# A change to a kernel

A Trainium2 kernel in raw Bass. Each change is traced through the code before it is run; then its result is given, and at the end why.

## The inputs

From the reference program:

~~~python
D_MODEL = 1024
BATCH = 1
SEQ = 512
DEPTH = 2
DEC_BATCH = 8
DEC_SEQ = 8
PAST_LEN = 2048
PAGE_SIZE = 128
N_HEADS = 16
HEAD_DIM = D_MODEL // N_HEADS
KV_HEADS = 2
GROUP = N_HEADS // KV_HEADS
IDX_HEADS = 8
IDX_DIM = 64
TOPK_MAX = 256
WINDOW = 128
N_BUCKETS = 32
MAX_DISTANCE = 128
D_FF = 2688
RMS_EPS = 1e-6
Q_BLOCK = 128
N_A_LAYERS = (DEPTH + 1) // 2
N_B_LAYERS = DEPTH // 2
QW = N_HEADS * HEAD_DIM
KVW = KV_HEADS * HEAD_DIM
A_SPLITS = (QW, QW + KVW, QW + 2 * KVW, QW + 2 * KVW + IDX_HEADS * IDX_DIM,
            QW + 2 * KVW + IDX_HEADS * IDX_DIM + IDX_DIM)
A_IN = A_SPLITS[-1] + IDX_HEADS
B_SPLITS = (QW, QW + KVW)
B_IN = QW + 2 * KVW
NEG = float(np.finfo(np.float32).min)
kernel_name = 'hybrid_dsa_swa_macaron_step'
_drawn_inputs = setup_inputs
def setup_inputs(seed: int = 0) -> dict:
    key = jax.random.key(seed)
    ks = jax.random.split(key, 18)
    n_pages = PAST_LEN // PAGE_SIZE
    n_pool = (5 * DEC_BATCH * n_pages) // 4
    def nrm(k, shape, scale=1.0):
        return jax.random.normal(k, shape, jnp.float32) * scale
    page_table = jax.random.permutation(ks[5], n_pool)[:DEC_BATCH * n_pages].reshape(DEC_BATCH, n_pages).astype(jnp.int32)
    return {
        'x_prompt': nrm(ks[0], (BATCH, SEQ, D_MODEL)),
        'x_sample': nrm(ks[1], (DEC_BATCH, DEC_SEQ, D_MODEL)),
        'cache_kv': nrm(ks[2], (N_A_LAYERS, n_pool, PAGE_SIZE, 2, KV_HEADS, HEAD_DIM)),
        'cache_idx': nrm(ks[3], (N_A_LAYERS, n_pool, PAGE_SIZE, IDX_DIM)),
        'state_win_kv': nrm(ks[4], (N_B_LAYERS, DEC_BATCH, WINDOW, 2, KV_HEADS, HEAD_DIM)),
        'page_table': page_table,
        'rel_bias': nrm(ks[6], (N_BUCKETS, N_HEADS), 0.5),
        'ffn_norm': 1.0 + nrm(ks[7], (DEPTH, 2, D_MODEL), 0.1),
        'ffn_w_gate': nrm(ks[8], (DEPTH, 2, D_MODEL, D_FF), D_MODEL ** -0.5),
        'ffn_w_up': nrm(ks[9], (DEPTH, 2, D_MODEL, D_FF), D_MODEL ** -0.5),
        'ffn_w_down': nrm(ks[10], (DEPTH, 2, D_FF, D_MODEL), D_FF ** -0.5),
        'mix_norm': 1.0 + nrm(ks[11], (DEPTH, D_MODEL), 0.1),
        'a_w_in': nrm(ks[12], (N_A_LAYERS, D_MODEL, A_IN), D_MODEL ** -0.5),
        'a_w_out': nrm(ks[13], (N_A_LAYERS, QW, D_MODEL), QW ** -0.5),
        'b_w_in': nrm(ks[14], (N_B_LAYERS, D_MODEL, B_IN), D_MODEL ** -0.5),
        'b_w_out': nrm(ks[15], (N_B_LAYERS, QW, D_MODEL), QW ** -0.5),
        'b_sinks': nrm(ks[16], (N_B_LAYERS, N_HEADS)),
        'final_norm': 1.0 + nrm(ks[17], (D_MODEL,), 0.1),
    }
def setup_inputs(seed=0):
    import zlib
    import numpy as np
    out = dict(_drawn_inputs(seed))
    spreads = {}
    factors = {'b_sinks': 5.248}
    for name, (base, spread) in spreads.items():
        noise = np.random.default_rng([zlib.crc32(name.encode()), seed]).standard_normal(out[name].shape)
        drawn = base * np.exp(spread * noise) if base else spread * noise
        out[name] = jnp.asarray(drawn.astype(out[name].dtype))
    for name, factor in factors.items():
        out[name] = (out[name] * factor).astype(out[name].dtype)
    return out
~~~

## The kernel

This version passes the check below. Parts that the changes do not touch are left out, as marked.

~~~python
# ... lines 1 to 3 stand in the diff
import numpy as np
from concourse import mybir
# ... lines 6 to 11 stand in the diff
P = 128
D = 1024
ND = D // P
SEQ = 512
NQT = SEQ // P
NB, NT = 8, 8
NS = NB * NT
# ... lines 19 to 25 left out
HEADS, HD, KVH = 16, 64, 2
GRP = HEADS // KVH
IH, IDIM = 8, 64
# ... lines 29 to 31 left out
KEYS = PAST + NT
NEAR = P + NT
TOPK_P = min(256, SEQ // 4)
TOPK_S = min(256, KEYS // 4)
QW, KVW = HEADS * HD, KVH * HD
# ... lines 37 to 39 left out
TAKEN = -3.0e38
# ... lines 41 to 43 left out
HALVES = 2
SEGK = PAST // HALVES
SEGW = SEGK + NT
RING = 3
DB = NF // RING
GU_CHUNKS, DN_CHUNKS = 2 * NF, ND * RING
A_CHUNKS, B_CHUNKS = 1 + IH // 2 + 2 + GRP, 2 + GRP
def layout():
    at, chunk, acc, event = {}, 0, 0, 1
# ... lines 53 to 56 left out
        at[name] = (chunk, acc, event)
        chunk, acc, event = chunk + chunks, acc + accs, event + events
    return at
class Steps:
    def __init__(self, eng, sem):
        self.eng, self.sem, self.n, self.i, self.per = eng, sem, 0, None, 0
    def mark(self, ins):
        ins.then_inc(self.sem, 1)
        self.n += 1
    def settle(self):
        self.eng.wait_ge(self.sem, self.n if self.i is None else self.i * self.per + self.n)
    def done(self, ins):
        self.mark(ins)
        self.settle()
    def loop(self, i, per):
        self.i, self.per, self.first = i, per, self.n
# ... lines 73 to 75 left out
def mixer_memory(sb, L):
    m = {}
    def mb(c, name, shape, dt=F32):
        m[name] = sb(c, name + L, shape, dt)
    with ExitStack() as c:
# ... lines 81 to 103 left out
        if L == "A":
# ... lines 105 to 125 left out
            with ExitStack() as c2:
                mb(c2, "kv0room", [P, NPG * 2 * KVW])
                mb(c2, "p", [P, 2, KVH, SEQ])
                mb(c2, "pt", [P, KVH, NQT, P])
                mb(c2, "otok", [P, GRP, P])
            mb(c, "kvroom", [P, 2 * NPG * 2 * KVW])
# ... lines 132 to 138 stand in the diff
            mb(c, "qbd", [P, NB, P])
            with ExitStack() as c2:
                mb(c2, "kist", [P, 2, NPG, IDIM])
                mb(c2, "rP", [P, 2, 2, SEQ])
            with ExitStack() as c2:
# ... lines 144 to 157 left out
        else:
# ... lines 159 to 169 left out
                mb(c2, "pts", [P, NB, P])
            mb(c, "striproom", [P, KVH * GRP * 2 * P])
            mb(c, "vT", [P, TOK])
# ... lines 173 to 179 stand in the diff
    return m
def bass_hybrid_step(nc, io):
    at = layout()
    ctx = ExitStack()
    with ctx:
        def sb(c, name, shape, dt=F32):
            return c.enter_context(nc.sbuf_tensor(name, shape, dt))
        def sem(name):
            return ctx.enter_context(nc.semaphore(name))
        X = sb(ctx, "X", [P, ND, TOK])
        with ExitStack() as c:
            ytok = sb(c, "ytok", [P, NTT, D])
# ... lines 192 to 198 stand in the diff
        ident = sb(ctx, "ident", [P, P])
        identb = sb(ctx, "identb", [P, P], BF16)
        ones = sb(ctx, "ones", [P, P])
        gains = sb(ctx, "gains", [P, 7 * ND])
        warm = sb(ctx, "warm", [P, 4])
# ... lines 204 to 217 left out
        mixers = {L: mixer_memory(sb, L) for L in "AB"}
        psum = ctx.enter_context(nc.psum_tensor("psum", [P, 8, SEQ], F32))
        bank = [psum[:, k, :] for k in range(8)]
# ... lines 221 to 243 left out
        dve_step, act_step = sem("dve_step"), sem("act_step")
        both = ("mix_in", "strip_in", "strip_hi", "strip_set", "kvt_ps", "kvt_sb", "vnew_ps", "vnew_sb", "qbd_set", "qk_ps", "nm_set", "p_set",
                "pt_ps", "pt_evac", "pv_ps", "ri_set", "r_ps", "r_set", "o_evac", "ot_evac", "ktS_ps", "ktS_evac", "qkS_ps", "nmS_set",
# ... lines 247 to 253 stand in the diff
        def used(n):
            return n + 1 + RING
        def over(name):
            n = dict(ffn=GU_CHUNKS + DN_CHUNKS, inA=A_CHUNKS, inB=B_CHUNKS, out=ND)
            return used(at[name][0] + n[name if name in n else name[:3]] - 1)
        def gh_base(name):
            return NF * int(name[3]) + 1
        low_slots = [(at["inA"][0] + A_CHUNKS - KVH - 1 + n) % RING for n in range(KVH)]
        def strip_low(L, n):
# ... lines 263 to 268 stand in the diff
        Y_BANKS = (bank[2 * spare], bank[2 * spare + 1], bank[6])
        Y_LAST, Y_SUM = PS[spare], bank[7]
        def token_tile(t):
# ... lines 272 to 276 left out
        def halves(ap):
# ... lines 278 to 287 left out
        def _(sp):
            def chunk(n, i, per, parts):
                s = n % RING
                sp.wait_ge(w_split, n + 1 + per * i)
                for dst, src in parts(WST[s]):
                    sp.dma_start(dst, src).then_inc(stage_in[s], 16)
# ... lines 294 to 407 left out
            for t in range(NQT):
# ... lines 409 to 411 left out
                sp.dma_start(io["y_prompt"][0, t * P:(t + 1) * P, :], ytok[:, t, :]).then_inc(y_out, 16)
        @block.gpsimd
        def _(pool):
# ... lines 415 to 418 left out
            pool.dma_start(identb[:, :], io["c_ident"]).then_inc(identb_in, 16)
            def split(n, i, per, width):
# ... lines 421 to 424 left out
                if i is not None:
                    pool.sem_inc(carried, 1)
                nc.gpsimd.tensor_copy(WSP[s][:, 0, 0:width], WST[s][:, 0:width]).then_inc(w_hi, 1)
                pool.wait_ge(w_hi, n + 1 + k)
                nc.gpsimd.tensor_tensor(WSP[s][:, 1, 0:width], WST[s][:, 0:width],
                                        WSP[s][:, 0, 0:width].bitcast(F32), ALU.subtract).then_inc(w_split, 1)
            def ffn(name):
                n0 = at[name][0]
                with pool.Fori(0, NF // RING) as i:
                    for j in range(2 * RING):
                        split(n0 + j, i, 2 * RING, ND * P)
                with pool.Fori(0, ND) as i:
# ... lines 437 to 458 stand in the diff
            for c in range(B_CHUNKS):
                split(at["inB"][0] + c, None, 0, ND * P)
            for t in range(ND):
                split(at["outB"][0] + t, None, 0, ND * P)
            ffn("ffn3")
        @block.tensor
        def _(pe):
# ... lines 466 to 583 left out
            def prompt_attention(L, m, ms, aend):
                units = [(i, g) for i in range(NQT) for g in range(GRP)]
# ... lines 586 to 588 left out
                def logits(u):
                    i, g = units[u]
                    k0, nk = key_range(L, i)
                    if u > 1:
                        pe.wait_ge(ms["p_set"], 2 * (u - 1))
                    if u > GRP and g == 1:
                        pe.wait_ge(ms["r_set"], 2 * i)
                    masked, w = L == "A" and i > 0, min(nk, 2 * P)
                    if masked:
                        pe.wait_ge(ms["pmask_set"], i)
                        pe.wait_ge(identb_in, 16)
                        for n in range(KVH):
                            mm(PS[u % 2][:, n, 0:nk], identb[:, :], m["pmask"][:, i - 1, 0:nk], start=True, stop=False)
                    if u == 0:
                        pe.wait_ge(ms["strip_set"], KVH)
                    for n in range(KVH):
                        for k, part in enumerate((m["stripH"][:, n], strip_low(L, n))):
                            mm(PS[u % 2][:, n, nk - w:nk], m["identr"][:, :], part[:, g, 2 * P - w:2 * P],
                               start=k == 0 and not masked, stop=False)
                    for n in range(KVH):
                        h = slice(n * HD, (n + 1) * HD)
                        ins = mm(PS[u % 2][:, n, 0:nk], m["qT"][h, g, i * P:(i + 1) * P], m["kT"][h, k0:k0 + nk],
                                 start=False, stop=True)
                    ins.then_inc(ms["qk_ps"], 1)
                def row_scales(i):
                    pe.wait_ge(ms["ri_set"], i + 1)
                    for g in range(GRP):
                        for n in range(KVH):
                            ins = mm(PS[1][n * HD:(n + 1) * HD, g // 4, g % 4 * P:(g % 4 + 1) * P],
# ... lines 618 to 651 stand in the diff
                pe.wait_ge(ms["qbd_set"], 1)
                pe.wait_ge(ms["maskS_set"], 1)
                pe.wait_ge(ms["selb_in"], 16)
                def keys(b, c):
                    pages = KT_TILES[c]
                    pe.wait_ge(ms[f"kv_in{b % KV_SLOTS}{c}"], 16 * len(pages) * (b // KV_SLOTS + 1))
# ... lines 658 to 666 left out
                def logits(b, c):
                    pe.wait_ge(ms["ktS_evac"], KT_GROUPS * b + c + 1)
                    if b:
                        pe.wait_ge(ms["psS_set"], PARTS * (b - 1) + c + 1)
                    q, k0 = m["qbd"][:, b, :], c * SEQ
                    half, s0 = divmod(k0, SEGK)
                    mm(LG[:, k0:k0 + SEQ], m["selb"][:, half, b, :], m["maskS"][:, s0:s0 + SEQ], start=True, stop=False)
                    ins = mm(LG[:, k0:k0 + SEQ], q, m["KT"][:, k0:k0 + SEQ], start=False, stop=True)
                    ins.then_inc(ms["qkS_ps"], 1)
                def new_logits():
# ... lines 677 to 681 left out
                    ins.then_inc(ms["newS_ps"], 1)
# ... lines 683 to 691 left out
                def values(b, k):
                    pe.wait_ge(ms["ptS_evac"], PT_GROUPS * b + k + 1)
                    if k == 0:
                        pe.wait_ge(ms["newS_set"], 1)
                        if b:
                            pe.wait_ge(ms["otS_evac"], b)
                    for j in PT_TILES[k]:
                        for n in range(KVH):
                            h, rows = slice(n * HD, (n + 1) * HD), slice(0, P if j < NPG else NT)
                            v = m[KV_OF[b % KV_SLOTS]][:, j, KVW + n * HD:KVW + (n + 1) * HD] if j < NPG else \
                                m["vnew"][:, b, h]
                            ins = mm(bank[7][h, PV_AT], v, m["pts"][rows, j, h], start=j == 0, stop=j == NPG)
                    if k == PT_GROUPS - 1:
                        ins.then_inc(ms["pvS_ps"], 1)
                def row_scales(b):
                    pe.wait_ge(ms["riS_set"], b + 1)
                    for n in range(KVH):
                        h = slice(n * HD, (n + 1) * HD)
                        ins = mm(bank[7][h, RI_AT], m["riS"][h, b:b + 1].to_broadcast([HD, HD]), ident[h, h], start=True,
                                 stop=True)
                    ins.then_inc(ms["otS_ps"], 1)
# ... lines 713 to 721 left out
                for b in range(NB):
                    more = b + 1 < NB
# ... lines 724 to 917 left out
        def _(act):
            fn = nc.scalar.activation
# ... lines 920 to 938 left out
            def final_update():
# ... lines 940 to 965 left out
                for t in range(DVE_ROWS, NTT):
                    fn(ytok[:, t, 0:D - P], ytok[:, t, 0:D - P], ACT.Copy, scale=rtok[:, t:t + 1]).then_inc(y_act, 1)
# ... lines 968 to 971 left out
                act.dma_start(io["y_sample"].rearrange("b t d -> (b t) d"), ytok[P - NS:P, t, :]).then_inc(y_out, 16)
            def root(e):
                act.wait_ge(var_done, e + 1)
                fn(rstd[:, :], rstd[:, :], ACT.Sqrt).then_inc(sd_done, 1)
            def ffn(name):
                n0, a0, e = at[name]
                root(e - 1)
                with act.Fori(0, NF // RING) as i:
                    for j in range(RING):
                        act.wait_ge(acc_evac, RING + a0 + 2 * j + 1 + 2 * RING * i)
                        fn(gs[:, j % 2, :], gs[:, j % 2, :], ACT.Silu).then_inc(silu_done, 1)
            def copy_rows(m, ms, L):
                for t in range(NTT):
                    w = min(P, TOK - t * P)
                    act.wait_ge(ms["kvt_ps"], t + 1)
                    fn(m["kvtok"][0:w, t, :], bank[6 + t % 2][0:w, 0:2 * KVW], ACT.Copy).then_inc(ms["kvt_sb"], 1)
# ... lines 988 to 993 left out
            def attention_loads(m, ms):
                act.wait_ge(g_out, 32)
                act.dma_start(m["strip"].rearrange("p n g x -> p (n g) x"),
                              bass.AP(tensor=gscr, offset=P - 1, ap=[[SKEW, P], [GW, HEADS], [1, 2 * P]]))\
                    .then_inc(ms["strip_in"], 16)
                for h in range(HEADS):
                    act.dma_start(m["biasS"][h * NT:(h + 1) * NT, :],
                                  bass.AP(tensor=gscr, offset=h * GW + P - 1, ap=[[SKEW, NT], [1, NEAR]]))\
# ... lines 1002 to 1013 stand in the diff
                            .then_inc(ms["p_set"], 1)
                def scales(i):
                    for h in range(2):
# ... lines 1017 to 1021 left out
                def high_parts(i):
                    for h in range(2):
                        act.wait_ge(ms["o_evac"], 2 * i + h + 1)
                        fn(XH[:, 4 * h:4 * h + 4, i * P:(i + 1) * P], m["otok"][:, 4 * h:4 * h + 4, :], ACT.Copy)\
                            .then_inc(ms["oh_set"], 1)
                exps(0)
                for u, (i, g) in enumerate(units):
                    if u + 1 < len(units):
                        exps(u + 1)
                    if L == "A" and i and g == 2:
                        high_parts(i - 1)
                    if L == "B" and g == GRP - 2:
# ... lines 1034 to 1044 stand in the diff
                if L == "A":
                    high_parts(NQT - 1)
            def paged_sample_attention(m, ms):
                def keys(b, c):
# ... lines 1049 to 1053 left out
                def exps(b, c):
# ... lines 1055 to 1059 left out
                    src = sample_logits[:, at_] if c < KT_GROUPS else m["newS"][:, b, :]
                    fn(m["ps"][:, at_], src, ACT.Exp, bias=m["nmS"][:, b:b + 1],
                       accum_out=m["rsP"][:, b, c:c + 1]).then_inc(ms["psS_set"], 1)
# ... lines 1063 to 1072 left out
            def window_sample_attention(m, ms):
                for half in range(2):
                    act.wait_ge(ms["ktS_ps"], half + 1)
                    fn(m["KT"][:, half * HALF_B:(half + 1) * HALF_B, :].rearrange("p b k -> p (b k)"),
                       bank[3 + half][:, :], ACT.Copy).then_inc(ms["ktS_evac"], 1)
                for k, group in enumerate(LOGIT_GROUPS):
                    act.wait_ge(ms["nmS_set"], k + 1)
                    for c, b in enumerate(group):
                        fn(m["ps"][:, b, :], bank[k][:, c * NEAR:(c + 1) * NEAR], ACT.Exp,
                           bias=m["nmS"][:, b:b + 1], accum_out=m["rsS"][:, b:b + 1]).then_inc(ms["psS_set"], 1)
# ... lines 1083 to 1089 left out
            for t in range(NTT):
                src = io["x_prompt"][0, t * P:(t + 1) * P, :] if t < NQT else \
# ... lines 1092 to 1109 left out
            for name, key in (("pairm", "c_pairm"), ("cmask", "c_cmask"), ("rep", "c_rep"), ("tailm", "c_tailm")):
                dst = m[name]
                dst = dst.rearrange("p a b -> p (a b)") if name == "pairm" else dst[:, :]
# ... lines 1113 to 1124 left out
            fn(m["kiw"][0:NS, NQT, :], bank[4][0:NS, NQT * kw:NTT * kw], ACT.Copy).then_inc(ms["kiw_sb"], 1)
# ... lines 1126 to 1128 left out
            act.dma_start(io["new_idx_prompt"][0, 0].rearrange("(t p) d -> p t d", p=P),
                          m["kiw"][:, 0:NQT, 0:IDIM]).then_inc(kiw_out, 16)
            act.dma_start(io["new_idx_sample"][0].rearrange("b t d -> (b t) d"), m["kiw"][0:NS, NQT, 0:IDIM])\
                .then_inc(kiw_out, 16)
            for kind, k in INDEX_ORDER:
# ... lines 1134 to 1140 left out
                else:
                    act.wait_ge(ms["dotsS_ps"], k + 1)
                    if k > 1:
                        act.wait_ge(ms["r_usedS"], k - 1)
                    fn(m["rS"][:, k % 2, :], bank[6 + k % 2][:, :], ACT.Relu, scale=IDIM ** -0.5)\
                        .then_inc(ms["rS_set"], 1)
            hi = slice(IDIM, 2 * IDIM)
# ... lines 1148 to 1153 stand in the diff
            act.dma_start(io["new_kv_sample"][0].rearrange("b t s n d -> (b t) (s n d)"), m["kvtok"][0:NS, NQT, :])\
                .then_inc(kv_out, 16)
# ... lines 1156 to 1164 stand in the diff
            update(2, layer=0)
            ffn("ffn1")
            update(3)
# ... lines 1168 to 1172 left out
            act.dma_start(m["kv"][:, :, :], io["state_win_kv"][0].rearrange("b k s n d -> k b (s n d)"))\
                .then_inc(ms["kv_in"], 16)
            act.dma_start(io["new_win_sample"][0, :, 0:P - NT].rearrange("b k s n d -> b (k s n d)"),
                          io["state_win_kv"][0, :, NT:P].rearrange("b k s n d -> b (k s n d)")).then_inc(kv_out, 16)
            sinks, last = io["b_sinks"][0], io["rel_bias"][NBUCK - 1]
            for dst, src in ((m["wm"][:, :], io["c_wmask"]), (m["wmS"][:, :], io["c_wmaskS"])):
                act.dma_start(dst, src).then_inc(ms["mix_in"], 16)
            with nc.allow_non_contiguous_dma(reason="16 numbers, spread over the rows of the heads"):
                for row, wide, tall in ((sinks, m["nsink"], m["nsinkS"][:, :]), (last, m["es"], m["esS"][:, 0:1])):
# ... lines 1182 to 1184 left out
                    act.dma_start(tall, bass.AP(tensor=row.tensor, offset=row.offset,
                                                ap=[[1, HEADS], [0, NT], [1, 1]])).then_inc(ms["mix_in"], 16)
# ... lines 1187 to 1191 left out
            act.dma_start(io["new_win_sample"][0, :, P - NT:P].rearrange("b k s n d -> b k (s n d)"),
                          m["kvtok"][0:NS, NQT, :]).then_inc(kv_out, 16)
# ... lines 1194 to 1201 left out
        def _(dve):
            tt, stt, ts = nc.vector.tensor_tensor, nc.vector.scalar_tensor_tensor, nc.vector.tensor_scalar
# ... lines 1204 to 1260 left out
            def ffn(name):
                n0, a0, e = at[name]
                rms(e - 1)
                with dve.Fori(0, NF // RING) as i:
                    steps.loop(i, 6 * RING)
                    for j in range(RING):
# ... lines 1267 to 1274 left out
                        evacuate(a + 1, slice(0, P), us[:, :], 1.0).then_inc(acc_evac, 1)
# ... lines 1276 to 1293 left out
            def block_diagonal(m, ms, aend):
                steps.done(nc.vector.memset(m["qbd"][:, :, :], 0.0))
                dve.wait_ge(acc_evac, aend + RING)
                for n in range(KVH):
                    h = slice(n * HD, (n + 1) * HD)
                    dst = m["qbd"][h].rearrange("p b (n g t) -> p n g b t", n=KVH, g=GRP)[:, n]
                    ins = nc.vector.tensor_copy(dst, m["qT"][h, :, SEQ:TOK].rearrange("p g (b t) -> p g b t", b=NB))
                ins.then_inc(ms["qbd_set"], 1)
            def prompt_attention(L, m, ms, between, after):
                units = [(i, g) for i in range(NQT) for g in range(GRP)]
                def row_scales(i):
                    dve.wait_ge(ms["p_set"], 2 * GRP * (i + 1))
                    rs, ri = m["rs"][:, i], m["ri"][:, i]
                    if L == "B":
# ... lines 1308 to 1315 stand in the diff
                        tt(o, bank[6 + h], o, ALU.mult).then_inc(ms["o_evac"], 1)
                def parts(i):
                    for h in range(2):
                        s = (slice(0, P), slice(4 * h, 4 * h + 4), slice(i * P, (i + 1) * P))
                        o = m["otok"][:, 4 * h:4 * h + 4, :]
                        if L == "A":
                            dve.wait_ge(ms["oh_set"], 2 * i + h + 1)
                        else:
                            dve.wait_ge(ms["o_evac"], 2 * i + h + 1)
                            steps.done(nc.vector.tensor_copy(XH[s], o))
                        tt(XL[s], o, XH[s].bitcast(F32), ALU.subtract).then_inc(ms["ot_evac"], 1)
# ... lines 1327 to 1334 stand in the diff
                    ins = nc.vector.tensor_reduce(nm, PS[u % 2][:, :, 0:nk], AX, ALU.max, negate=True)
                    if L == "B":
                        steps.done(ins)
                        ins = tt(nm, nm, m["nsink"][:, :, g], ALU.min)
                    ins.then_inc(ms["nm_set"], 1)
                    if L == "B" and g == GRP - 1:
# ... lines 1341 to 1343 left out
                        tt(m["es"][:, :, :], m["nm"][:, i], m["nsink"][:, :, :], ALU.subtract).then_inc(ms["es_in"], 1)
                    if g == 0 and i:
                        row_scales(i - 1)
                    if g == 3 and i:
# ... lines 1348 to 1354 stand in the diff
                def maxima(b, c):
                    dve.wait_ge(ms["qkS_ps"], KT_GROUPS * b + c + 1)
                    part = LG[:, c * SEQ:(c + 1) * SEQ]
# ... lines 1358 to 1361 left out
                    if c == KT_GROUPS - 1:
                        steps.settle()
                        nc.vector.tensor_reduce(m["nmS"][:, b:b + 1], m["nmP"][:, b, :], AX, ALU.min)                            .then_inc(ms["nmS_set"], 1)
# ... lines 1365 to 1375 left out
                def outputs(b):
# ... lines 1377 to 1383 left out
                    tt(XL[at_], o, XH[at_].bitcast(F32), ALU.subtract).then_inc(ms["otS_evac"], 1)
                dve.wait_ge(ms["newS_ps"], 1)
                tt(m["newS"][:, :, :], bank[7][:, 0:NB * NT].rearrange("p (b t) -> p b t", b=NB),
                   m["biasS"][:, P:NEAR].unsqueeze(1).to_broadcast([P, NB, NT]), ALU.add).then_inc(ms["newS_set"], 1)
                dve.wait_ge(ms["newS_set"], 1)
# ... lines 1389 to 1404 left out
            def window_sample_attention(m, ms):
# ... lines 1406 to 1428 left out
                for half in range(2):
                    dve.wait_ge(ms["otS_ps"], half + 1)
                    part = []
                    for n in range(KVH):
                        h = slice(n * HD, (n + 1) * HD)
                        src = bank[1 + half][h, :].rearrange("p (b c) -> p b c", b=HALF_B)[:, :, n * HD:(n + 1) * HD]
# ... lines 1435 to 1477 left out
            scs = m["scs"]
# ... lines 1479 to 1499 left out
            def sample_scores(q):
                if q < HALVES:
                    dve.wait_ge(ms["r_usedS"], (q + 1) * NB)
                    nc.vector.tensor_copy(scs[:, q * SEQ:(q + 1) * SEQ], bank[4 + q][:, :]).then_inc(ms["s_evac"], 1)
                else:
                    dve.wait_ge(ms["r_usedS"], SAMPLE_DOTS + 1)
                    tt(scs[NS:P, SEGK:SEGW], bank[6][NS:P, 0:NT], m["tailm"][NS:P, :], ALU.add)\
                        .then_inc(ms["s_evac"], 1)
                    dve.wait_ge(ms["s_evac"], HALVES + 1)
# ... lines 1509 to 1520 stand in the diff
                    for i in blocks:
                        if i in done:
                            dve.wait_ge(dve_step, done[i])
# ... lines 1524 to 1532 stand in the diff
            ROUNDS = TOPK_P // 8
            for v in range(PROMPT_DOTS):
                add_scores(v)
                if v >= 4:
                    prompt_rounds((1,), ROUNDS * (v - 4) // 8, ROUNDS // 8)
            select(1)
            sample_scores(0)
# ... lines 1540 to 1612 stand in the diff
            update(e, 1.0, a0 + A_CHUNKS, lambda d: used(n1 + d), deferred=True)
            ffn("ffn1")
            ffn("ffn2")
            m, ms = mixers["B"], MS["B"]
# ... lines 1617 to 1620 left out
            dve.wait_ge(ms["mix_in"], 16 * N_MIX["B"])
            dve.wait_ge(ms["strip_in"], 16 * (1 + HEADS))
# ... lines 1623 to 1626 left out
            for g in range(GRP):
                project(n0 + 2 + g, a0 + 2 + g, [(both, m["qT"][:, g, :], HD ** -0.5)])
                n, step = divmod(g, 3)
                if n < KVH:
                    strip, strip_hi, strip_lo = m["strip"][:, n, :, :], m["stripH"][:, n, :, :], strip_low("B", n)
# ... lines 1632 to 1636 left out
                    else:
                        tt(strip_lo, strip, strip_hi.bitcast(F32), ALU.subtract).then_inc(ms["strip_set"], 1)
            def after(u):
# ... lines 1640 to 1647 left out
            ts(us[:, :], X[:, ND - 1, :], gain(6, ND - 1), None, ALU.mult).then_inc(fin_x, 1)
            dve.wait_ge(early_set, 1)
            dve.wait_ge(late_ps, 1)
            stt(rtok[:, :], Y_SUM[:, NTT:2 * NTT], 1.0 / D, early_sum[:, :], ALU.mult, ALU.add).then_inc(rtok_var, 1)
# ... lines 1652 to 1662 left out
PROMPT_DOTS = (NQT - 1) * IH // 2
SAMPLE_DOTS = HALVES * NB
INDEX_ORDER = [("prompt", 0)]
# ... lines 1666 to 1671 stand in the diff
    first = 0 if L == "A" else max(0, i - 1) * P
    return first, (i + 1) * P - first
KT_TILES = [list(range(NPG))[k:k + 4] for k in range(0, NPG, 4)]
PT_TILES = [list(range(NPG + 1))[k:k + 4] for k in range(0, NPG + 1, 4)]
KT_GROUPS, PT_GROUPS = len(KT_TILES), len(PT_TILES)
# ... lines 1677 to 1680 left out
def constants():
# ... lines 1682 to 1695 left out
    selb = np.zeros((P, HALVES, NB, P), np.float32)
# ... lines 1697 to 1721 left out
def kernel(**inputs):
# ... lines 1723 to 1725 left out
    arrays, io = {}, {}
    given = {name: np.ascontiguousarray(a) for name, a in inputs.items()}
    given.update(constants())
    for name, a in given.items():
        arrays[f"in_{name}"] = a
        io[name] = nc.dram_tensor(f"in_{name}", a.shape, mybir.dt.from_np(a.dtype), kind="ExternalInput").ap()
    for name, shape in _OUTS:
        io[name] = nc.dram_tensor(f"out_{name}", shape, F32, kind="ExternalOutput").ap()
# ... lines 1734 to 1736 left out
~~~

## The check

Each version is built for the chip and then run in the instruction-level simulator with its race detector on. The run must end, and the outputs must be finite and agree with the reference within bounds. A version can fail by a data race, a semaphore race, a deadlock, NaN or inf, wrong values, a read of memory that it has not written, or a refusal by the build. The simulator fills memory that was never written with NaN and refuses most reads of bytes that still belong to an earlier tile. The race detector takes semaphore waits and drains, with what follows from them, as order. Queue order serves between TensorE's matmuls and transposes, except in the row-tile case below; on another engine it does not order a compute instruction's write after an earlier compute instruction's read, whatever the distance. It also counts as data races, when nothing orders them, two engines on one PSUM bank and 32-partition quadrant, reads included; two matmuls from different row tiles of one tiling mode into one bank and quadrant; and two Pool instructions in which different Q7 cores both read or both write the same 16 partitions, the cores being counted from each operand's start partition. A wait on an engine's compute instruction covers its earlier compute instructions. Most reads of SBUF or PSUM bytes last written under another tensor's name are refused, padding included.

## Change 1, to the kernel above

~~~diff
--- before.py
+++ after.py
@@ -1,3 +1,4 @@
+import itertools
 import math
 from contextlib import ExitStack
 import concourse.bass as bass
@@ -6,6 +7,7 @@
 F32 = mybir.dt.float32
 F32R = mybir.dt.float32r
 BF16 = mybir.dt.bfloat16
+I32 = mybir.dt.int32
 ALU = mybir.AluOpType
 ACT = mybir.ActivationFunctionType
 AX = mybir.AxisListType.X
@@ -132,7 +134,9 @@
             with ExitStack() as c2:
                 mb(c2, "pairm", [P, NB, NS])
             mb(c, "maskS", [P, SEGW], BF16)
-            mb(c, "lists", [P, HALVES, TOPK_S])
+            mb(c, "flags", [P, SEGW], BF16)
+            mb(c, "count", [P, 2, 2, 2])
+            mb(c, "seek", [P, 4], I32)
             mb(c, "cut", [P, 8])
             with ExitStack() as c2:
                 mb(c2, "wbl", [P, NB, P])
@@ -173,7 +177,7 @@
             with ExitStack() as c2:
                 mb(c2, "strip", [P, KVH, GRP, 2 * P])
             mb(c, "p", [P, 2, KVH, SEQ])
-            mb(c, "pt", [P, KVH, NQT, P])
+            mb(c, "pt", [P, 2, KVH, 2, P])
             mb(c, "otok", [P, GRP, P])
             mb(c, "ptsn", [NT, NB, P])
             mb(c, "os", [P, NB, P])
@@ -192,7 +196,12 @@
         XS = sb(ctx, "XS", [P, 2, ND, TOK], F32R)
         XH, XL = XS[:, 0], XS[:, 1]
         WST = [sb(ctx, f"WST{s}", [P, ND * P]) for s in range(RING)]
-        WSP = [sb(ctx, f"WSP{s}", [P, 2, ND * P], F32R) for s in range(RING)]
+        WSP = []
+        for s in range(RING):
+            if s == (at["inA"][0] + A_CHUNKS - 1) % RING:
+                with ExitStack() as c:
+                    pt_odd = sb(c, "pt_odd", [P, KVH, NQT, P])
+            WSP.append(sb(ctx, f"WSP{s}", [P, 2, ND * P], F32R))
         rstd = sb(ctx, "rstd", [P, TOK])
         squares = sb(ctx, "squares", [P, 2, TOK])
         ssum, sq = squares[:, 0], squares[:, 1]
@@ -247,7 +256,7 @@
                 "psS_set", "ptS_ps", "ptS_evac", "pvS_ps", "osS_set", "otS_ps", "otS_evac")
         only = {"A": ("kiw_ps", "kiw_sb", "rep_ps", "wbl_set", "qis_set", "kist_in0", "kist_in1", "kict_ps", "kic_set",
                       "dotsP_ps", "dotsS_ps", "rP_set", "rS_set", "r_usedS", "r_usedP", "s_evac", "pmask_set", "maskS_set", "selb_in",
-                      "cm_used", "lists_set", "lists_in", "oh_set", "newS_ps", "newS_set", "riS_set") + tuple(f"kv_in{s}{c}" for s in range(KV_SLOTS)
+                      "cm_used", "seek_set", "count_set", "count_in", "oh_set", "newS_ps", "newS_set", "riS_set") + tuple(f"kv_in{s}{c}" for s in range(KV_SLOTS)
                                                                    for c in range(KT_GROUPS)),
                 "B": ("es_in", "es_set", "kv_in", "ptnS_evac", "esS_in", "esS_set")}
         MS = {L: {k: sem(k + L) for k in both + only[L]} for L in "AB"}
@@ -263,6 +272,16 @@
             if L == "B":
                 return mixers[L]["stripL"][:, n, :, :]
             return WSP[low_slots[n]].rearrange("p a c -> p (a c)").rearrange("p (g x) -> p g x", g=GRP)
+        def turned_counts(L):
+            return list(itertools.accumulate(KVH if key_range(L, i)[1] > 2 * P else 1 for i in range(NQT) for g in range(GRP)))
+        def turned_place(L, u, n, nk):
+            if nk > 2 * P:
+                return bank[4 + n], u - 1
+            return bank[4 + u % 2][:, n * nk:(n + 1) * nk], u - 2
+        def weights_of(L, u):
+            if L == "B":
+                return mixers[L]["pt"][:, u % 2]
+            return pt_odd if u % 2 else mixers[L]["pt"]
         norm_of = {0: 0, 1: 4, 2: 1, 3: 2, 4: 5, 5: 3}
         STAT = PS[3]
         spare = (at["ffn3"][1] + GU_CHUNKS + 2) % RING
@@ -437,22 +456,32 @@
                     for q in range(RING):
                         split(n0 + GU_CHUNKS + q, i, RING, DB * P)
             ffn("ffn0")
+            m, ms = mixers["A"], MS["A"]
+            def exchange(k):
+                pool.wait_ge(ms["count_set"], k + 1)
+                parity, n = k % 2, 1 if k < BITS else 2
+                for dst, src in ((slice(0, NS), slice(NS, P)), (slice(NS, P), slice(0, NS))):
+                    pool.dma_start(m["count"][dst, parity, 1, 0:n], m["count"][src, parity, 0, 0:n])\
+                        .then_inc(ms["count_in"], 16)
+            first = 1 + IH // 2 + RING
             for c in range(A_CHUNKS):
+                if c >= first:
+                    exchange(c - first)
                 split(at["inA"][0] + c, None, 0, ND * (IDIM + IH) if c == 0 else ND * P)
+            done = A_CHUNKS - first
             for n in range(KVH):
-                m, ms = mixers["A"], MS["A"]
+                exchange(done + n)
                 pool.wait_ge(ms["strip_hi"], n + 1)
                 pool.wait_ge(w_used, used(at["inA"][0] + A_CHUNKS - KVH - 1 + n))
                 nc.gpsimd.tensor_tensor(strip_low("A", n), m["strip"][:, n, :, :], m["stripH"][:, n, :, :].bitcast(F32),
                                         ALU.subtract).then_inc(ms["strip_set"], 1)
-            pool.dma_start(mixers["A"]["selb"].rearrange("s h b r -> s (h b r)"), io["c_selb"])\
-                .then_inc(MS["A"]["selb_in"], 16)
-            lists = mixers["A"]["lists"]
-            pool.wait_ge(MS["A"]["lists_set"], 1)
-            for dst, src in ((slice(0, NS), slice(NS, P)), (slice(NS, P), slice(0, NS))):
-                pool.dma_start(lists[dst, 1, :], lists[src, 0, :]).then_inc(MS["A"]["lists_in"], 16)
+            for k in range(done + KVH, BITS + 1):
+                exchange(k)
+            pool.dma_start(m["selb"].rearrange("s h b r -> s (h b r)"), io["c_selb"]).then_inc(ms["selb_in"], 16)
             pool.wait_ge(MS["A"]["qk_ps"], NQT * GRP)
             for t in range(ND):
+                if t < RING and (at["outA"][0] + t) % RING == (at["inA"][0] + A_CHUNKS - 1) % RING:
+                    pool.wait_ge(MS["A"]["pv_ps"], NQT * GRP)
                 split(at["outA"][0] + t, None, 0, ND * P)
             ffn("ffn1")
             ffn("ffn2")
@@ -618,34 +647,46 @@
                                      m["ri"][:, i, n, g:g + 1].to_broadcast([P, HD]), ident[:, :], start=True, stop=True)
                         if g % 4 == 3:
                             ins.then_inc(ms["r_ps"], 1)
-                logits(0)
-                logits(1)
-                for u, (i, g) in enumerate(units):
-                    k0, nk = key_range(L, i)
+                turned = turned_counts(L)
+                def transposed(u):
+                    i, g = units[u]
+                    nk = key_range(L, i)[1]
                     for n in range(KVH):
                         pe.wait_ge(ms["p_set"], 2 * u + n + 1)
-                        if u > 0:
-                            pe.wait_ge(ms["pt_evac"], 2 * u - 1 + n)
+                        out, free = turned_place(L, u, n, nk)
+                        if free >= 0:
+                            pe.wait_ge(ms["pt_evac"], turned[free] if nk <= 2 * P or n else turned[free] - 1)
                         for k in range(nk // P):
-                            ins = nc.tensor.transpose(bank[4 + n][:, k * P:(k + 1) * P],
-                                                      m["p"][:, u % 2, n, k * P:(k + 1) * P], ident[:, :])
-                        ins.then_inc(ms["pt_ps"], 1)
-                    more = u + 2 < len(units)
-                    if g == GRP - 1:
-                        row_scales(i)
-                    elif more:
-                        logits(u + 2)
-                    pe.wait_ge(ms["pt_evac"], 2 * u + 2)
+                            ins = nc.tensor.transpose(out[:, k * P:(k + 1) * P], m["p"][:, u % 2, n, k * P:(k + 1) * P],
+                                                      ident[:, :])
+                        if n or nk > 2 * P:
+                            ins.then_inc(ms["pt_ps"], 1)
+                def values(u):
+                    i, g = units[u]
+                    k0, nk = key_range(L, i)
+                    pe.wait_ge(ms["pt_evac"], turned[u])
                     if g % 4 == 0 and i > 0:
                         pe.wait_ge(ms["o_evac"], 2 * (i - 1) + g // 4 + 1)
                     for k in range(nk // P):
                         for n in range(KVH):
                             ins = mm(bank[6 + g // 4][n * HD:(n + 1) * HD, g % 4 * P:(g % 4 + 1) * P],
-                                     m["kvtok"][:, k0 // P + k, KVW + n * HD:KVW + (n + 1) * HD], m["pt"][:, n, k, :],
-                                     start=k == 0, stop=k == nk // P - 1)
+                                     m["kvtok"][:, k0 // P + k, KVW + n * HD:KVW + (n + 1) * HD],
+                                     weights_of(L, u)[:, n, k, :], start=k == 0, stop=k == nk // P - 1)
                     ins.then_inc(ms["pv_ps"], 1)
+                logits(0)
+                logits(1)
+                for u, (i, g) in enumerate(units):
+                    more = u + 2 < len(units)
+                    transposed(u)
+                    if g == GRP - 1:
+                        row_scales(i)
+                    elif more:
+                        logits(u + 2)
+                    if u:
+                        values(u - 1)
                     if g == GRP - 1 and more:
                         logits(u + 2)
+                values(len(units) - 1)
             def paged_sample_attention(m, ms):
                 LG = sample_logits
                 pe.wait_ge(ms["o_evac"], 2 * NQT)
@@ -1002,12 +1043,13 @@
                         .then_inc(ms["strip_in"], 16)
             def prompt_attention(L, m, ms):
                 units = [(i, g) for i in range(NQT) for g in range(GRP)]
+                turned = turned_counts(L)
                 def exps(u):
                     i, g = units[u]
                     nk = key_range(L, i)[1]
                     act.wait_ge(ms["nm_set"], u + 1)
                     if u > 1:
-                        act.wait_ge(ms["pt_ps"], 2 * (u - 1))
+                        act.wait_ge(ms["pt_ps"], turned[u - 2])
                     for n in range(KVH):
                         fn(m["p"][:, u % 2, n, 0:nk], PS[u % 2][:, n, 0:nk], ACT.Exp,
                            bias=m["nm"][:, i, n, g:g + 1], accum_out=m["rs"][:, i, n, g:g + 1])\
@@ -1034,11 +1076,17 @@
                         act.wait_ge(ms["es_in"], i + 1)
                         fn(m["es"][:, :, :], m["es"][:, :, :], ACT.Exp).then_inc(ms["es_set"], 1)
                     nk = key_range(L, i)[1]
-                    for n in range(KVH):
-                        act.wait_ge(ms["pt_ps"], 2 * u + n + 1)
-                        if u:
-                            act.wait_ge(ms["pv_ps"], u)
-                        fn(m["pt"][:, n, 0:nk // P, :].rearrange("p a b -> p (a b)"), bank[4 + n][:, 0:nk], ACT.Copy)\
+                    if u > 1:
+                        act.wait_ge(ms["pv_ps"], u - 1)
+                    if nk > 2 * P:
+                        for n in range(KVH):
+                            act.wait_ge(ms["pt_ps"], turned[u] - 1 + n)
+                            fn(weights_of(L, u)[:, n, 0:nk // P, :].rearrange("p a b -> p (a b)"), bank[4 + n][:, 0:nk],
+                               ACT.Copy).then_inc(ms["pt_evac"], 1)
+                    else:
+                        act.wait_ge(ms["pt_ps"], turned[u])
+                        fn(weights_of(L, u)[:, :, 0:nk // P, :].rearrange("p n a b -> p n (a b)"),
+                           bank[4 + u % 2][:, 0:KVH * nk].rearrange("p (n k) -> p n k", n=KVH), ACT.Copy)\
                             .then_inc(ms["pt_evac"], 1)
                     if g == GRP - 1:
                         scales(i)
@@ -1148,6 +1196,12 @@
             act.wait_ge(ms["dotsS_ps"], SAMPLE_DOTS + 1)
             act.wait_ge(ms["r_usedS"], SAMPLE_DOTS - 1)
             fn(m["rS"][hi, 0, 0:NS], bank[7][hi, 0:NS], ACT.Relu, scale=IDIM ** -0.5).then_inc(ms["rS_set"], 1)
+            def count(k):
+                act.wait_ge(ms["seek_set"], k)
+                fn(m["maskS"][:, :], m["scw"][:, :], ACT.Sign, bias=m["seek"][:, 0:1].bitcast(F32),
+                   accum_out=m["count"][:, k % 2, 0, 0:1]).then_inc(ms["count_set"], 1)
+            count(1)
+            count(2)
             copy_rows(m, ms, "A")
             act.dma_start(io["new_kv_prompt"][0, 0].rearrange("(t p) s n d -> p t (s n d)", p=P),
                           m["kvtok"][:, 0:NQT, :]).then_inc(kv_out, 16)
@@ -1156,9 +1210,12 @@
             act.wait_ge(ms["r_usedS"], SAMPLE_DOTS + 1)
             act.wait_ge(kiw_out, 32)
             attention_loads(m, ms)
-            act.wait_ge(ms["strip_in"], 16 * (1 + HEADS))
-            for n in range(KVH):
-                fn(m["stripH"][:, n, :, :], m["strip"][:, n, :, :], ACT.Copy).then_inc(ms["strip_hi"], 1)
+            for k in range(3, SIGN_COUNTS + 1):
+                count(k)
+                n = k - 6
+                if 0 <= n < KVH:
+                    act.wait_ge(ms["strip_in"], 16 * (1 + HEADS))
+                    fn(m["stripH"][:, n, :, :], m["strip"][:, n, :, :], ACT.Copy).then_inc(ms["strip_hi"], 1)
             prompt_attention("A", m, ms)
             paged_sample_attention(m, ms)
             act.wait_ge(kv_out, 32)
@@ -1308,8 +1365,8 @@
                         dve.wait_ge(ms["es_set"], i + 1)
                         steps.done(tt(rs, rs, m["es"][:, :, :], ALU.add))
                     nc.vector.reciprocal(ri, rs).then_inc(ms["ri_set"], 1)
-                def products(i):
-                    for h in range(2):
+                def products(i, halves):
+                    for h in halves:
                         dve.wait_ge(ms["r_set"], 2 * i + h + 1)
                         dve.wait_ge(ms["pv_ps"], GRP * i + 4 * h + 4)
                         o = m["otok"][:, 4 * h:4 * h + 4, :].rearrange("p g t -> p (g t)")
@@ -1327,8 +1384,8 @@
                 for u, (i, g) in enumerate(units):
                     if g == 0:
                         between(i)
-                    if g == 1 and i:
-                        products(i - 1)
+                    if g in (1, 2) and i:
+                        products(i - 1, (g - 1,))
                     k0, nk = key_range(L, i)
                     dve.wait_ge(ms["qk_ps"], u + 1)
                     nm = m["nm"][:, i, :, g]
@@ -1348,7 +1405,7 @@
                         parts(i - 1)
                     after(u)
                 row_scales(NQT - 1)
-                products(NQT - 1)
+                products(NQT - 1, (0, 1))
                 parts(NQT - 1)
             def paged_sample_attention(m, ms):
                 LG = sample_logits
@@ -1509,12 +1566,6 @@
             def prompt_step(i, k):
                 top = m["mx8p"][:, i - 1, :]
                 return nc.vector.max(top, scp[i]) if k % 2 == 0 else nc.vector.match_replace(scp[i], top, scp[i], TAKEN)
-            def sample_step(k):
-                top = m["lists"][:, 0, k // 2 * 8:k // 2 * 8 + 8]
-                src = m["scw"] if k > 1 else scs
-                if k % 2 == 0:
-                    return nc.vector.max(top, src[:, :])
-                return nc.vector.match_replace(m["scw"][:, :], top, src[:, :], TAKEN)
             def prompt_rounds(blocks, first, count):
                 done = {}
                 for k in range(2 * first, 2 * (first + count)):
@@ -1524,9 +1575,42 @@
                         steps.mark(prompt_step(i, k))
                         done[i] = steps.n
                 steps.settle()
-            def sample_rounds(first, count):
-                for k in range(2 * first, 2 * (first + count)):
-                    steps.done(sample_step(k))
+            seek, cut = m["seek"], m["cut"]
+            z, zx, less = (seek[:, c:c + 1] for c in range(3))
+            seg, top, above, level, need = (cut[:, c:c + 1] for c in range(5))
+            def own(k, n=0):
+                return m["count"][:, k % 2, 0, n:n + 1]
+            def other(k, n=0):
+                return m["count"][:, k % 2, 1, n:n + 1]
+            def sign(k):
+                return -2 ** 31 if 1 <= k <= SIGN_COUNTS else 0
+            def odd_scores():
+                bits = m["rP"].rearrange("p a b c -> p (a b c)")[:, 0:SEGW].bitcast(I32)
+                steps.done(ts(bits, scs[:, :].bitcast(I32), 31, 1, ALU.logical_shift_right, ALU.bitwise_xor))
+                steps.done(stt(m["scw"][:, :].bitcast(I32), scs[:, :].bitcast(I32), -2, bits, ALU.bitwise_and, ALU.bitwise_or))
+            def count(k):
+                if not sign(k):
+                    dve.wait_ge(ms["seek_set"], k)
+                    ts(m["flags"][:, :], scs[:, :], z.bitcast(F32), None, ALU.is_ge, ALU.add,
+                       accum_out=own(k)).then_inc(ms["count_set"], 1)
+            def decide(k):
+                bit = BITS - 1 - k
+                dve.wait_ge(ms["count_in"], 32 * (k + 1))
+                if k == 0:
+                    steps.done(tt(need, own(k), other(k), ALU.add))
+                    steps.done(ts(less, need, float(TOPK_S), -1.0, ALU.is_lt, ALU.mult))
+                    ts(z, less, 2 ** (bit - 1) + sign(k + 1), None, ALU.bitwise_xor).then_inc(ms["seek_set"], 1)
+                else:
+                    limit = 2 * TOPK_S - HALVES * SEGW if sign(k) else TOPK_S
+                    steps.done(ts(less, own(k), other(k), float(limit), ALU.add, ALU.is_lt))
+                    stt(z, less, bit, zx, ALU.logical_shift_left, ALU.bitwise_xor).then_inc(ms["seek_set"], 1)
+                if bit:
+                    after = (sign(k + 1) ^ sign(k + 2)) | (2 ** (bit - 2) if bit > 1 else 0)
+                    dve.wait_ge(ms["seek_set"], k + 1)
+                    steps.done(ts(zx, z, after, None, ALU.bitwise_xor))
+            def search(k):
+                decide(k)
+                count(k + 1)
             def select(i):
                 ts(m["pmask"][:, i - 1, 0:(i + 1) * P], scp[i], TAKEN / 2, MASK, ALU.is_gt, ALU.mult)\
                     .then_inc(ms["pmask_set"], 1)
@@ -1540,73 +1624,61 @@
             prompt_rounds((2, 3), 0, 3)
             sample_scores(1)
             sample_scores(2)
-            rounds, taken = 3, 0
+            rounds = 3
+            odd_scores()
+            steps.done(nc.vector.memset(seek[:, :], 0))
+            ts(m["flags"][:, :], scs[:, :], z.bitcast(F32), None, ALU.is_ge, ALU.add,
+               accum_out=own(0)).then_inc(ms["count_set"], 1)
             c = 1 + IH // 2
             outs = [(m["kT"][:, :], 1.0), (m["vT"][:, :], 1.0)] + [(m["qT"][:, g, :], HD ** -0.5) for g in range(GRP)]
             for k, (dst, factor) in enumerate(outs):
                 project(n0 + c + k, a0 + c + k, [(both, dst, factor)])
                 if k == 2:
                     steps.done(nc.vector.tensor_copy(m["identr"][:, :], ident[:, :]))
-                more = min(2, ROUNDS - rounds)
+                search(k)
+                more = min(2 if k < 4 else 1, ROUNDS - rounds)
                 if more:
                     prompt_rounds((2, 3), rounds, more)
                     rounds += more
                     if rounds == ROUNDS:
                         select(2)
                         select(3)
-                more = 2 - more if k + 1 < len(outs) else 0
-                sample_rounds(taken, more)
-                taken += more
             def strips(i):
                 if i == 0:
                     dve.wait_ge(ms["strip_in"], 16 * (1 + HEADS))
             def selections(u):
-                if u in sample_units:
-                    sample_rounds(taken + sample_units.index(u), 1)
-                    if u == sample_units[-1]:
-                        dve.sem_inc(ms["lists_set"], 1)
-                if u == early:
+                k = len(outs) + u
+                if k < BITS - 1:
+                    search(k)
+                elif k == BITS - 1:
+                    decide(k)
+                    threshold()
+                elif k == BITS:
                     sample_cut()
-                if u == early + 1:
-                    sample_ties()
-                if u == early + 2:
+                elif k == BITS + 1:
                     sample_mask()
-                if u == early + 3:
+                elif k == BITS + 2:
                     block_diagonal(m, ms, a0 + A_CHUNKS)
             ranks = squares.rearrange("p a t -> p (a t)")[:, 0:SEGW]
-            cut = m["cut"]
-            seg, top, above, level, need = (cut[:, c:c + 1] for c in range(5))
-            own, other = m["lists"][:, 0, :], m["lists"][:, 1, :]
             rank, scw = ranks[:, :], m["scw"][:, :]
+            def threshold():
+                dve.wait_ge(ms["seek_set"], BITS)
+                steps.done(ts(zx, z, 0x7F800000, None, ALU.bitwise_and))
+                steps.done(ts(level, zx.bitcast(F32), 0.0, None, ALU.is_gt))
+                steps.done(tt(top, z.bitcast(F32), level, ALU.mult))
+                ts(m["flags"][:, :], scs[:, :], top, None, ALU.is_gt, ALU.add, accum_out=own(BITS))
+                ts(scw, scs[:, :], top, None, ALU.is_equal, ALU.add, accum_out=own(BITS, 1)).then_inc(ms["count_set"], 1)
             def sample_cut():
-                dve.wait_ge(ms["lists_in"], 32)
-                K = TOPK_S
-                pair = ranks[:, 0:K + 1]
-                steps.mark(tt(pair[:, 0:K - 1], own[:, 0:K - 1], other[:, K - 2::-1], ALU.min))
-                steps.mark(nc.vector.tensor_copy(pair[:, K - 1:K + 1], m["lists"][:, :, K - 1]))
-                steps.settle()
-                steps.done(nc.vector.tensor_reduce(top, pair, AX, ALU.max))
-                flags = ranks[:, 0:2 * K]
-                steps.mark(ts(flags, m["lists"][:, :, :].rearrange("p a k -> p (a k)"), top, None, ALU.is_gt))
-                same = ranks[:, 2 * K:3 * K]
-                steps.mark(ts(same, other, top, None, ALU.is_equal))
-                steps.settle()
-                steps.mark(nc.vector.tensor_reduce(above, flags, AX, ALU.add))
-                steps.mark(nc.vector.tensor_reduce(level, same, AX, ALU.add))
-                steps.settle()
-                steps.done(stt(need, level, seg, above, ALU.mult, ALU.add))
-                steps.done(ts(need, need, -1.0, float(K), ALU.mult, ALU.add))
-            def sample_ties():
-                steps.done(ts(scw, scs[:, :], top, None, ALU.is_equal))
-                steps.done(nc.vector.tensor_tensor_scan(rank, scw, scw, 0.0, ALU.add, ALU.max))
+                dve.wait_ge(ms["count_set"], BITS + 1)
+                steps.mark(nc.vector.tensor_tensor_scan(rank, scw, scw, 0.0, ALU.add, ALU.max))
+                dve.wait_ge(ms["count_in"], 32 * (BITS + 1))
+                steps.done(tt(above, own(BITS), other(BITS), ALU.add))
+                steps.done(stt(need, other(BITS, 1), seg, above, ALU.mult, ALU.add))
+                steps.done(ts(need, need, -1.0, float(TOPK_S), ALU.mult, ALU.add))
             def sample_mask():
                 steps.done(stt(scw, rank, need, scw, ALU.is_le, ALU.mult))
                 steps.done(stt(scw, scs[:, :], top, scw, ALU.is_le, ALU.subtract))
                 ts(m["maskS"][:, :], scw, MASK, None, ALU.mult).then_inc(ms["maskS_set"], 1)
-            early = NQT * GRP - 4
-            left = TOPK_S // 8 - taken
-            assert left <= early - 1
-            sample_units = [k * (early - 1) // left for k in range(left)]
             prompt_attention("A", m, ms, strips, selections)
             paged_sample_attention(m, ms)
             n1, _, e = at["outA"]
@@ -1666,6 +1738,7 @@
 for _k in range(SAMPLE_DOTS):
     INDEX_ORDER += [("prompt", _k + 1)] * (_k + 1 < PROMPT_DOTS) + [("sample", _k)]
 KV_SLOTS = 3
+BITS, SIGN_COUNTS = 32, 10
 HALF_B = NB // 2
 LOGIT_GROUPS = [list(range(NB))[k:k + 3] for k in range(0, NB, 3)]
 def key_range(L, i):
~~~

### Trace

**Step 1. Inventory, in diff order.**
- Imports: `itertools`, and `I32`.
- Mixer A memory: `lists` goes; `flags` BF16, `count [P,2,2,2]`, `seek [P,4]` I32 arrive.
- Mixer B: `pt` becomes `[P,2,KVH,2,P]`.
- `pt_odd` is allocated and released just before one `WSP` slot.
- Semaphores: `lists_set`, `lists_in` out; `seek_set`, `count_set`, `count_in` in.
- Helpers: `turned_counts`, `turned_place`, `weights_of`.
- Pool: `exchange(k)` between splits; a `pv_ps` wait before one outA split.
- PE: transposes use banks 4/5 alternately; `values(u-1)` runs one unit late.
- ACT: new evacuation waits; Sign counts; `stripH` copies after counts 6 and 7.
- DVE: bitwise threshold search replaces sample rounds; `products` split by half; mask work moves earlier.
- Constants: `BITS, SIGN_COUNTS = 32, 10`.

**Step 2. Space and names.** `lists` held 2·256·4 = 2048 B. The new tiles take 1032·2 + 32 + 16 = 2112 B, a growth of 64 B. B's `pt` stays at 4096 B. `pt_odd` is 4096 B inside an 8192 B slot. The whole-kernel total cannot be formed from the printed lines. No printed line still names `lists`, `early` or `sample_rounds`.

**Step 3. Does `pt_odd` meet live weights?** Its slot is `(inA+14)%3`; `low_slots` are `(inA+12)%3` and `(inA+13)%3`, so the three differ. ACT first writes it at u=1 after `act.wait_ge(ms["pt_ps"], turned[u])`; those transposes follow chunk 14's matmuls on PE, and that wait covers them. With outA following inA, outA's t=2 reuses the slot, and pool waits `pv_ps` at NQT*GRP = 32, after PE's last read. `WSP` is then rewritten at full width. Closed by the `pv_ps` wait.

**Step 4. Transposes by hand.** For A, nk is 128, 256, 384, 512, so `turned` is 1..16 for u=0..15, then 18, 20, ... 48. For B it is 1..32.
- u=0 fills bank 4, u=1 bank 5; u=2 waits `pt_evac` ≥ turned[0] = 1.
- u=16, n=0: bank 4, free=15, waits 15, which is u=14's evacuation. n=1: bank 5, waits 16, which is u=15's.
- u=17, n=0: waits turned[16]-1 = 17, u=16's first evacuation.
- u=31 waits 45 and 46.

At nk=256 two heads fill exactly 512 columns. PE increments once for small nk, twice for large; ACT increments `pt_evac` alike. No bank is rewritten before its evacuation.

**Step 5. Weight slots.** ACT evacuates u into parity u%2 after `pv_ps` ≥ u-1, meaning values 0..u-2 are done. That frees the same parity. `p[:, u%2]` is rewritten by `exps(u)` after `pt_ps` ≥ turned[u-2]. A's `pt` and `pt_odd` share a shape; B's halves hold two key tiles, enough for nk=256.

**Step 6. Can late values deadlock against split products?** At PE u=7: transposes 7, `row_scales(0)`, values(6), logits(9), which waits `r_set` 2. ACT at u=7 evacuates 7 after `pv_ps` 6, then runs `scales(0)`; nothing there needs logits(9). DVE at u=9 does half 0 with `pv_ps` 4. DVE at u=10 needs `pv_ps` 8, which is values(7), issued at PE u=8 after logits(10), needing only exps(8). values(8) needs `o_evac` 1 from DVE u=9; values(12) needs 2. ACT's `high_parts(0)` at u=10 first runs exps(11), needing `nm_set` 12; DVE sets that at u=11 before `parts(0)` waits `oh_set`. The last trip, values(31), waits turned[31] = 48, reached by ACT's last evacuation. The order advances.

**Step 7. Exchange against the weight stream.** `first` = 8, so exchange 0..6 precede splits 8..14, 7 and 8 precede the strip subtractions, and 9..32 follow. DVE's `search(k)` follows chunk 5+k. Split 14 needs count(6), which needs decide(5) after chunk 10; chunk 10 is split behind exchange(2). Counts 1 and 2 precede `copy_rows`. Count 3 follows `copy_rows` and `attention_loads`, while DVE stands at decide(3). The `kvt_ps` and `g_out` producers are left out; that of `kvt_ps` would have to precede chunk 11 on PE. No printed line puts them later. ACT copies `stripH` after counts 6 and 7; pool's exchanges 7 and 8 need counts 7 and 8. No printed cycle.

**Step 8. Are `count` slots and sums ordered?** `own(k+2)` is written only after `seek_set` k+2, from decide(k+1), which waited `count_in` 32(k+2). Exchange k+1 is issued only after `count_set` k+2, itself after exchange k landed. So the shared semaphore never mixes rounds, and the full sum is demanded. `count_set` comes from DVE (0), ACT (1..10), DVE (11..32), chained by `seek_set`. Threshold's third `ts`, into `flags`, has no increment, but that of the fourth, into `scw`, covers it.

**Step 9. Search arithmetic.** Round 0: `less` is -1 or 0; z = less ^ 0xC0000000, giving bias -2.0, or 0x3FFFFFFF for a negative threshold 0xBFFFFFFF. Later `less` is 1 or 0, with no multiply, so the shift toggles one bit. The xor `after` sets bit-2 and flips the sign between counts 10 and 11 at decide(9): -2^31 | 2^20. Can Sign return zero? `odd_scores` gives positives low bit 1 and negatives 0; trials have the opposite, so no tie, and S < 512-2064 = -1552 equals fewer than 256. Rounds 11..31 use raw `scs`, so the last bits are exact. Round 31 has bit 0 and leaves no pending sign. Denormal results are zeroed by `level`. Bitwise operands are all I32; the Trainium skill's raw-bit mode makes immediates raw patterns. Accumulators are fp32, with only their scrap outputs in BF16.

**Step 10. Scratch.** `odd_scores` writes `rP`; the DVE readers settled in earlier rounds. Does a later tenant of those bytes arrive early? ACT's loads come after `count(1)`, hence after `seek_set` 1. SP's loads are left out. `maskS` gets Sign junk from ACT, then DVE's mask at u=23, chained through `count_in`. `scw` is last read by ACT count 10, long before threshold at u=21. `seek` is zeroed before use; all 128 partitions of `other` come from the two DMAs.

**Step 11. Ties and mask.** `need = 256 - (other_eq*seg + above)` with `above = own + other`; the scan over `scw` waits `count_set` 33, and `steps.done` settles it before `sample_mask`. This gives the first equal keys in order. Block-diagonal at u=24 only needs the projections.

**Step 12. Forecast.** No fault was found. The riskiest new access is ACT writing `pt_odd` over weight bytes, closed by `pt_ps` at first use and pool's `pv_ps` 32 at the end. Remaining doubt lies in the unseen `kvt_ps` and `g_out` order (deadlock) and builder checks on tiny DMAs and integer immediates. A pass is expected.

Verdict before the run: it passes the check (chance of passing: 77 in 100).

### Result

The version passed the check.

## Why change 1 passed

A near version failed with a data race:

~~~text
RaceCondition: Single-core race (core 0)
READ(scwA) without proper synchronization with prior op WRITE(scwA) which is DVE instruction #616, but this READ is only synchronized with DVE instructions through #614.
Prior Instruction I-14157 : DVE TensorScalarPtr out=[dt.float32@scwA_set:[[1032, 128], [1, 1032]], dt.float32@countA_set+1:[[8, 128], [1, 1]]] in=[dt.float32@scsA_set:[[1032, 128], [1, 1032]], dt.float32@cutA_set+1:[[8, 128], [1, 1]]] op0=AluOpType.is_equal reverse0=False op1=AluOpType.add reverse1=False apply_transpose=False is_tensor_scalar_addr=False is_scalar_tensor_tensor=False is_tensor_tensor_scan=False negate_second_output=False  update:S[count_setA]++1
[cut]
~~~

From that version to this one:

~~~diff
--- before.py
+++ after.py
@@ -1670,4 +1670,5 @@
                 ts(scw, scs[:, :], top, None, ALU.is_equal, ALU.add, accum_out=own(BITS, 1)).then_inc(ms["count_set"], 1)
             def sample_cut():
+                dve.wait_ge(ms["count_set"], BITS + 1)
                 steps.mark(nc.vector.tensor_tensor_scan(rank, scw, scw, 0.0, ALU.add, ALU.max))
                 dve.wait_ge(ms["count_in"], 32 * (BITS + 1))
~~~

The most fragile place is the equality flags in `scw`, handed from `threshold()` to `sample_cut()` on one engine. The last `ts` of `threshold` writes the equality flags into `scw` and only does `.then_inc(ms["count_set"], 1)`; it is not a `steps.done`. The scan in `sample_cut` then reads `scw`. `dve.wait_ge(ms["count_set"], BITS + 1)` keeps this right: counts 0 to 31 and the threshold make 33 increments, so 33 means that write has finished.

The near version lacked that line. Its message names the pair in part: the write is I-14157, the `is_equal` TensorScalarPtr into `scwA`, DVE #616, with `count_setA` as its update. The unsynchronized read of `scwA` is likely the scan. It was ordered only through #614, likely the settled `tt(top, ...)`. The wait on `count_in` would imply the order, but it stands after the scan.

The rule comes from the message and the Trainium skill's VectorE page alike: program order on the Vector engine does not by itself make a read after a write safe. The rest of the search is chained in the same manner: `decide(k)` waits `32 * (k + 1)` on `count_in` before reading either count.

On a chip. No chip run of this version is shown, and a pass in the simulator leaves that open.

The trace in hindsight. The forecast was right. Step 11 decided it: it closes the scan's read of `scw` by the wait on `count_set` 33, the very line that the near version lacked. Step 8's chain of `count_set`, `count_in` and `seek_set` closes the rest of the exchange. 

Step 7 left the producers of `kvt_ps` and `g_out` open, step 10 SP's loads, and step 3 assumed that outA follows inA; all three rest on left-out lines. The pass settles for the simulator that no deadlock or race arises there, and that the build accepts the integer immediates and the small exchange DMAs.

To carry over. When a Vector instruction's only completion signal is a semaphore meant for another engine, check that a later Vector instruction reading its main output stands behind a wait on that semaphore, or behind another wait or a drain from which its completion follows; a wait placed after the read does not help.
